# A change to a kernel

A Trainium2 kernel in raw Bass. Each change is traced through the code before it is run; then its result is given, and at the end why.

## The inputs

From the reference program:

~~~python
D_MODEL = 2048
BATCH = 1
SEQ = 256
DEPTH = 1
MLA_HEADS = 8
MLA_Q_RANK = 512
MLA_KV_RANK = 256
MLA_NOPE_DIM = 128
MLA_ROPE_DIM = 64
MLA_V_DIM = 128
MLA_QK_DIM = MLA_NOPE_DIM + MLA_ROPE_DIM
MLA_Q_BLOCK = 128
MOBA_HEADS = 8
MOBA_HEAD_DIM = 128
MOBA_BLOCK = 256
MOBA_TOPK = 3
MOBA_Q_CHUNK = 32
MLA_WIDTH = MLA_HEADS * MLA_V_DIM
MOBA_WIDTH = MOBA_HEADS * MOBA_HEAD_DIM
MIX_WIDTH = MLA_WIDTH + MOBA_WIDTH
IN_SPLITS = (MLA_Q_RANK, MLA_KV_RANK, MLA_ROPE_DIM, MOBA_WIDTH, MOBA_WIDTH, MOBA_WIDTH)
IN_PROJ_DIM = sum(IN_SPLITS)
FFN_DIM = 5632
ROPE_THETA = 10000.0
NORM_EPS = 1e-6
NEG_INF = -1e30
kernel_name = "hymba_mla_moba_macaron_block"
_drawn_inputs = setup_inputs
def setup_inputs(seed: int = 0) -> dict:
    key = jax.random.key(seed)
    ks = jax.random.split(key, 24)
    def w(k, fan_in, fan_out):
        return jax.random.normal(k, (DEPTH, fan_in, fan_out), jnp.float32) * fan_in ** -0.5
    def g(k, n):
        return 1.0 + 0.02 * jax.random.normal(k, (DEPTH, n), jnp.float32)
    return {
        "x": jax.random.normal(ks[0], (BATCH, SEQ, D_MODEL), jnp.float32),
        "ffn1_pre_g": g(ks[1], D_MODEL),
        "ffn1_w_gate": w(ks[2], D_MODEL, FFN_DIM),
        "ffn1_w_up": w(ks[3], D_MODEL, FFN_DIM),
        "ffn1_w_down": w(ks[4], FFN_DIM, D_MODEL),
        "ffn1_post_g": g(ks[5], D_MODEL),
        "mix_pre_g": g(ks[6], D_MODEL),
        "w_in": w(ks[7], D_MODEL, IN_PROJ_DIM),
        "mla_q_norm_g": g(ks[8], MLA_Q_RANK),
        "mla_kv_norm_g": g(ks[9], MLA_KV_RANK),
        "mla_w_uq": w(ks[10], MLA_Q_RANK, MLA_HEADS * MLA_QK_DIM),
        "mla_w_ukv": w(ks[11], MLA_KV_RANK, MLA_HEADS * (MLA_NOPE_DIM + MLA_V_DIM)),
        "mla_out_g": g(ks[12], MLA_WIDTH),
        "moba_out_g": g(ks[13], MOBA_WIDTH),
        "w_out": w(ks[14], MIX_WIDTH, D_MODEL),
        "mix_post_g": g(ks[15], D_MODEL),
        "ffn2_pre_g": g(ks[16], D_MODEL),
        "ffn2_w_gate": w(ks[17], D_MODEL, FFN_DIM),
        "ffn2_w_up": w(ks[18], D_MODEL, FFN_DIM),
        "ffn2_w_down": w(ks[19], FFN_DIM, D_MODEL),
        "ffn2_post_g": g(ks[20], D_MODEL),
    }
def setup_inputs(seed=0):
    import zlib
    import numpy as np
    out = dict(_drawn_inputs(seed))
    spreads = {}
    factors = {'ffn1_pre_g': 3.056,
     'ffn1_post_g': 4.423,
     'mla_q_norm_g': 6.387,
     'mla_kv_norm_g': 4.056,
     'mla_out_g': 22.667,
     'moba_out_g': 21.73,
     'mix_post_g': 10.629,
     'ffn2_pre_g': 19.875,
     'ffn2_post_g': 35.069}
    for name, (base, spread) in spreads.items():
        noise = np.random.default_rng([zlib.crc32(name.encode()), seed]).standard_normal(out[name].shape)
        drawn = base * np.exp(spread * noise) if base else spread * noise
        out[name] = __import__('jax').numpy.asarray(drawn.astype(out[name].dtype))
    for name, factor in factors.items():
        out[name] = (out[name] * factor).astype(out[name].dtype)
    return out
~~~

## The kernel

This version passes the check below. Parts that the changes do not touch are left out, as marked.

~~~python
from collections import namedtuple
from contextlib import ExitStack
import numpy as np
import concourse.bass as bass
from concourse import mybir
P = 128
TILES = 2
TOKENS = P * TILES
D = 2048
DC = D // P
FFN = 5632
FB = 256
N_FB = FFN // FB
FC = FFN // P
HEADS = 8
HD = 128
ROPE = 64
Q_RANK, KV_RANK = 512, 256
QC, KVC = Q_RANK // P, KV_RANK // P
BANK = 512
# ... lines 21 to 33 left out
IN_BLOCKS, UQ_BLOCKS, UKV_BLOCKS, OUT_BLOCKS = 8, 4, 4, 4
# ... lines 35 to 37 left out
DOWN1 = GU1 + 4 * N_FB
DP = 32
IN = DOWN1 + DP
UQ = IN + 4 * IN_BLOCKS
UKV = UQ + UQ_BLOCKS
OUT = UKV + UKV_BLOCKS
GU2 = OUT + 4 * OUT_BLOCKS
DOWN2 = GU2 + 4 * N_FB
# ... lines 46 to 57 left out
T_UQ = T_QK + 4
T_UKV = T_UQ + UQ_BLOCKS
T_GU2 = T_UKV + UKV_BLOCKS
K_GU1 = T_GU1
# ... lines 62 to 68 stand in the diff
ACT = mybir.ActivationFunctionType
F32 = mybir.dt.float32
F32R = mybir.dt.float32r
BF16 = mybir.dt.bfloat16
Piece = namedtuple("Piece", "index slot fills split")
PLAIN = 4
def fills_before(first):
    return first // RAW - (2 * (UNITS - 1) + DP // RAW) * (first >= IN)
def piece(first, i=0, step=0):
# ... lines 78 to 81 left out
def unit_behind(v):
    return unit_at(v.half + v.odd, 1 - v.odd)
def down_chunks(n):
    return 2 * D_CHUNKS + 2 * (n % HALF)
L1, L2, L3, L4 = range(PLAIN)
LAST_UNIT = unit_at((UNITS - 2) // 2, 1)
O_P3, O_P1, O_P7, O_P6, O_P2, O_P5, O_P4 = range(5, 12)
# ... lines 89 to 98 left out
D_GROUPS = 4
# ... lines 100 to 105 left out
def build_layer(nc, x, xT_in, stream, paired, gains, post_gains, rope, out):
    ctx = ExitStack()
    with ctx:
        def sb(name, shape, dt=F32, stack=ctx):
            return stack.enter_context(nc.sbuf_tensor(name, shape, dt))
        def sem(name):
            return ctx.enter_context(nc.semaphore(name))
# ... lines 113 to 150 left out
        with ExitStack() as s:
            hid_split = sb("hid_split", [P, 2, 2, 2, TOKENS], F32R, s)
# ... lines 153 to 156 left out
        with ExitStack() as s:
            sb("junk_at", [P, 2, 2, 2, TOKENS], F32, s)
            junk = sb("junk", [P, D], BF16, s)
# ... lines 160 to 170 left out
        with ExitStack() as s:
            scaled = sb("scaled", [P, TILES, D], F32, s)
# ... lines 173 to 181 left out
        gain_row = sb("gain_row", [P, D])
# ... lines 183 to 185 left out
        with ExitStack() as s:
            part1 = sb("part1", [P, TILES, BANK], F32, s)
            part0 = sb("part0", [P, TILES, BANK], F32, s)
        sumsq = sb("sumsq", [P, TILES, 4])
        var = sb("var", [P, 10, TILES])
# ... lines 191 to 201 left out
        banks = ctx.enter_context(nc.psum_tensor("banks", [P, 8, BANK], F32))
# ... lines 203 to 218 left out
        piece_used = sem("piece_used")
        tile0_done = sem("tile0_done")
        rows_ready = sem("rows_ready")
        quad_turned = sem("quad_turned")
        act_hi_ready = sem("act_hi_ready")
        act_ready = sem("act_ready")
        squared = sem("squared")
# ... lines 226 to 261 left out
        side_hi_ready = sem("side_hi_ready")
        side_ready = sem("side_ready")
        end_kept = sem("end_kept")
        end_step = sem("end_step")
# ... lines 266 to 271 stand in the diff
        last_var_ready = sem("last_var_ready")
        last_rs_ready = sem("last_rs_ready")
        scores_ready = sem("scores_ready")
        peaked = sem("peaked")
# ... lines 276 to 288 left out
        def tile_of(t):
            return slice(t * P, (t + 1) * P)
        def quarter(k):
            return slice(k * BANK, (k + 1) * BANK)
        def down_banks(half, t):
            return ((6, 0), (2, 4))[half][t]
# ... lines 295 to 336 left out
        def per_unit(stage, u, count, n):
            return u * count + (ffn(stage) * count * (UNITS - 1) - count + n)
# ... lines 339 to 383 left out
        def rs_of(job, t=TILES - 1):
# ... lines 385 to 387 left out
        def _(sp):
# ... lines 389 to 471 left out
            def load_down_stage(stage, gain_row_use):
# ... lines 473 to 477 left out
                for n in range(1, D_STEPS):
# ... lines 479 to 492 left out
                    last = group == D_GROUPS - 1
# ... lines 494 to 546 left out
            for t in range(TILES):
                for k in range(4):
                    sp.wait_ge(rows_ready, 24 + 4 * t + k + 1)
                    sp.dma_start(out_dram[:, t, quarter(k)], rows[:, t, quarter(k)]).then_inc(stored, 16)
            sp.wait_ge(stored, 16 * 4 * TILES)
        @block.gpsimd
        def _(pool):
# ... lines 554 to 562 left out
            steps, sums = [0], [0]
            def step(ins):
                ins.then_inc(var_ready, 1)
                steps[0] += 1
                pool.wait_ge(var_ready, steps[0])
            def inverse_rms(job, parts, width, factor, col=0):
                c = factor ** -2
                for n in range(parts):
                    for t in range(TILES):
                        sums[0] += 1
                        pool.wait_ge(squared, sums[0])
                        one = slice(t, t + 1)
                        if n == 0:
                            step(nc.gpsimd.tensor_scalar(var[:, job, one], sumsq[:, one, col], c / width, c * EPS,
                                                         ALU.mult, ALU.add))
# ... lines 578 to 583 stand in the diff
            def add_quads(stage, v):
                pool.wait_ge(sum_ready, per_unit(stage, v.u, 2, 1))
                nc.gpsimd.dma_start(quad_raw(R12), paired[bass.ds(quad_row(stage, v, R11), 1), :, :]
                                    .rearrange("o p n -> (o p) n"), accum_op=ALU.add).then_inc(sum1_landed, 16)
                pool.wait_ge(lo_ready, made(stage, v.u, O_P6))
                nc.gpsimd.dma_start(quad_raw(R11), paired[bass.ds(quad_row(stage, v, R21), 1), :, :]
                                    .rearrange("o p n -> (o p) n"), accum_op=ALU.add).then_inc(sum4_landed, 16)
# ... lines 591 to 616 left out
        def _(act):
# ... lines 618 to 633 left out
            def square(of, scratch, tile, col):
                if squares[0]:
                    act.wait_ge(squared, squares[0])
                nc.scalar.activation(scratch, of, ACT.Square, accum_out=sumsq[:, tile, col:col + 1])\
                  .then_inc(squared, 1)
                squares[0] += 1
            def gate(stage, b, parity):
                first, job = (B_GU1, R_PRE1) if stage == GU1 else (B_GU2, R_PRE2)
# ... lines 642 to 646 left out
            def plain_high(stage, v, k):
                if k == L1 and v.first:
                    free = stage + 7
                elif k == L1:
                    free = used(stage, v.u - 1, L3)
                elif k == L2 and v.first:
                    free = stage + 8
                elif k == L2:
                    free = used(stage, v.u - 1, L4)
                else:
                    free = used(stage, v.u, {L3: L1, L4: L2}[k])
                turn = plain_turn(v, k)
                act.wait_ge(plain_landed[turn], plain_fills(stage, v, k) * 16)
                act.wait_ge(piece_used, free)
                nc.scalar.activation(w_hi[:, turn, :], plain_raw(v, k), ACT.Copy).then_inc(hi_ready, 1)
            def operand_high(stage, v, op):
                if op in (O_P3, O_P1, O_P2):
                    q = OP_RAW[op]
                    act.wait_ge(pair_landed[q], v.u * 16 + 16 * ffn(stage) * QUAD_LOADS)
                if op == O_P3 and not v.first:
                    act.wait_ge(piece_used, used(stage, v.u - 1, O_P2))
                elif op == O_P1 and not v.first:
                    act.wait_ge(piece_used, used(stage, v.u - 1, O_P4))
                elif op == O_P7:
                    act.wait_ge(sum_ready, per_unit(stage, v.u, 2, 1))
                    act.wait_ge(op_used, per_unit(stage, v.u, 3, OP_COUNT[O_P1]))
                elif op == O_P6:
                    act.wait_ge(sum_ready, per_unit(stage, v.u, 2, 2))
                    act.wait_ge(op_used, per_unit(stage, v.u, 3, OP_COUNT[O_P3]))
                elif op == O_P5:
                    act.wait_ge(sum1_landed, per_unit(stage, v.u, 16, 16))
                    act.wait_ge(op_used, per_unit(stage, v.u, 3, OP_COUNT[O_P7]))
                elif op == O_P2:
                    act.wait_ge(piece_used, used(stage, v.u, O_P6))
                elif op == O_P4:
                    act.wait_ge(sum4_landed, per_unit(stage, v.u, 16, 16))
                    act.wait_ge(piece_used, used(stage, v.u, O_P5))
                nc.scalar.activation(op_hi[OP_SLOT[op]][:, :], op_raw(op), ACT.Copy)\
                  .then_inc(hi_ready if op in MADE else op_hi_ready, 1)
            def keep_part(stage, v, to, op):
                if op == O_P1 and not v.first:
                    act.wait_ge(taken, v.u * 4 + 2 * (B_GU1 if stage == GU1 else B_GU2))
                if op in USED:
                    act.wait_ge(piece_used, used(stage, v.u, op))
                else:
                    act.wait_ge(op_used, per_unit(stage, v.u, 3, OP_COUNT[op]))
                nc.scalar.copy(to, banks[:, OP_BANK[op], :]).then_inc(part_kept, 1)
# ... lines 694 to 698 left out
            def unit(stage, v, last=False):
                u = v.u
                if not v.first:
                    gate_mixed(stage, u * 2 - 1, part0, per_unit(stage, u - 1, 4, 3))
                operand_high(stage, v, O_P7)
                operand_high(stage, v, O_P6)
                plain_high(stage, v, L2)
                keep_part(stage, v, part0[:, 0, :], O_P1)
                plain_high(stage, v, L3)
                keep_hidden(stage, 1 if v.first else u * 2 - 2, u * 2 - 1)
                keep_part(stage, v, part1[:, 1, :], O_P7)
                operand_high(stage, v, O_P5)
                keep_part(stage, v, part0[:, 1, :], O_P6)
                operand_high(stage, v, O_P2)
                plain_high(stage, v, L4)
                keep_part(stage, v, part1[:, 0, :], O_P5)
                operand_high(stage, v, O_P4)
                if not last:
                    plain_high(stage, unit_behind(v), L1)
                gate_mixed(stage, u * 2, part1, per_unit(stage, u, 4, 1))
                if not last:
                    operand_high(stage, unit_behind(v), O_P3)
                keep_hidden(stage, u * 2 + 1, u * 2)
                if not last:
                    operand_high(stage, unit_behind(v), O_P1)
            def keep_hidden(stage, b, order):
                first = T_GU1 if stage == GU1 else T_GU2
                act.wait_ge(turned, order + (first + 1))
                nc.scalar.copy(hidT[:, bass.ds(2 * b, 2), :],
                               banks[:, 4, :].rearrange("p (c n) -> p c n", c=2)).then_inc(kept, 1)
# ... lines 729 to 793 left out
            def down_operand_high(gu_stage, stage, n):
                group, op = down_group(n), D_ORDER[n % len(D_ORDER)]
                if n == 0:
                    act.wait_ge(piece_used, used(gu_stage, LAST_UNIT.u, O_P4))
# ... lines 798 to 801 left out
                else:
                    act.wait_ge(down_sum_ready, down_sum(stage, group, {O_P7: 1, O_P5: 2, O_P6: 3, O_P4: 4}[op]))
                nc.scalar.activation(op_split_at(0), down_raw(op), ACT.Copy).then_inc(down_hi_ready, 1)
            def side_high(stage, group, k):
                if group == 0:
                    act.wait_ge(piece_used, stage)
# ... lines 808 to 820 left out
            def square_down(stage, half):
                done = (half + 1) * HALF
                for t in range(TILES):
                    if t == 0:
                        act.wait_ge(tile0_done, done + (DP + OUT_BLOCKS if stage == DOWN2 else 0))
                    else:
# ... lines 827 to 832 stand in the diff
                act.wait_ge(plain_landed[pc.split], 16 * (pc.fills + 1))
                for j in range(2):
                    cols = slice(j * D // 2, (j + 1) * D // 2)
                    nc.scalar.activation(w_hi[:, pc.split, cols], raw[:, pc.slot, cols], ACT.Copy)                      .then_inc(last_hi_ready, 1)
# ... lines 837 to 844 left out
            def down_proj(gu_stage, stage):
                take_pair_down(stage, 0)
                down_operand_high(gu_stage, stage, 0)
                side_high(stage, 0, SIDE_A11)
                take_pair_down(stage, 1)
                side_high(stage, 0, SIDE_SUMS)
                gate_mixed(gu_stage, N_FB - 1, part0, per_unit(gu_stage, UNITS - 1, 4, 3))
                for n in range(1, D_STEPS + 1):
                    half, i = (n - 1) // D_HALF, (n - 1) % D_HALF
                    ahead = HALF * half + i + 2
                    pc = down_piece_of(stage, ahead)
                    last = stage == DOWN2 and ahead == DP - 1
                    if not last:
                        take_high_down(pc)
                    if n < D_STEPS:
                        down_operand_high(gu_stage, stage, n)
                    if not last:
                        hid_high_down(pc, ahead)
                    group, op = down_group(n), D_ORDER[n % len(D_ORDER)]
                    if n == 2:
                        keep_hidden(gu_stage, N_FB - 2, N_FB - 1)
                    if op == O_P1 and n < D_STEPS:
                        side_high(stage, group, SIDE_SUMS)
                    elif op == O_P3:
                        side_high(stage, group, SIDE_REST)
                    elif op == O_P7 and group % 2:
                        keep_end(stage, half)
                    elif op == O_P4 and group < D_GROUPS - 1:
                        side_high(stage, group + 1, SIDE_A11)
                    if n == D_HALF:
                        take_pair_down(stage, HALF)
                        square_down(stage, 0)
                        take_pair_down(stage, HALF + 1)
# ... lines 878 to 1004 left out
            def square_out(n):
                for t in range(TILES):
                    if t == 0:
                        act.wait_ge(tile0_done, DP + n + 1)
                    else:
                        act.wait_ge(piece_used, OUT + 4 * n + 4)
                    square(result(n, t), junk[:, 0:BANK], t, n)
            def mix_out():
# ... lines 1013 to 1022 left out
                take_high(piece(GU2))
                square_out(OUT_BLOCKS - 1)
                take_high(piece(GU2 + 1))
            act.dma_start(gain[:, :], gains).then_inc(gains_landed, 16)
# ... lines 1027 to 1033 stand in the diff
            attention()
            mix_out()
            gate_up(GU2, 3)
            down_proj(GU2, DOWN2)
            take_high_last(down_piece_of(DOWN2, DP - 1))
            square_last()
        @block.vector
        def _(dve):
            def take_low(pc, width=PIECE):
                dve.wait_ge(hi_ready, pc.index + 1)
                nc.vector.tensor_tensor(w_lo[:, pc.split, 0:width], raw[:, pc.slot, 0:width],
                                        w_hi[:, pc.split, 0:width], ALU.subtract).then_inc(lo_ready, 1)
# ... lines 1046 to 1053 stand in the diff
                        out=act_split(turn, c)[1], in0=turned_chunk(turn, c),
                        scalar=gain[:, DC * turn + c:DC * turn + c + 1], in1=act_split(turn, c)[0], op0=ALU.mult, op1=ALU.subtract).then_inc(act_ready, 1)
            def multiply_hidden(stage, b, parity):
                turns, job, before = (T_GU1, R_PRE1, 0) if stage == GU1 else (T_GU2, R_PRE2, N_FB)
                if not (isinstance(b, int) and b == 0):
                    dve.wait_ge(turned, turns + b)
                for t in range(TILES):
                    dve.wait_ge(silu_ready, b * 2 + (2 * before + t + 1))
                    nc.vector.scalar_tensor_tensor(
                        out=hid[:, t, :], in0=result(parity, t)[:, FB:], scalar=rs[:, job, t:t + 1],
                        in1=silu[:, t, :], op0=ALU.mult, op1=ALU.mult).then_inc(taken, 1)
            def plain_low(stage, v, k):
                turn = plain_turn(v, k)
                dve.wait_ge(hi_ready, made(stage, v.u, k))
                nc.vector.tensor_tensor(w_lo[:, turn, :], plain_raw(v, k), w_hi[:, turn, :], ALU.subtract)\
                  .then_inc(lo_ready, 1)
            def operand_low(stage, v, op):
                if op in MADE:
                    dve.wait_ge(hi_ready, made(stage, v.u, op))
                else:
                    dve.wait_ge(op_hi_ready, per_unit(stage, v.u, 3, OP_COUNT[op]))
# ... lines 1075 to 1077 left out
            def sum3(stage, v):
                dve.wait_ge(pair_landed[R12], v.u * 16 + 16 * ffn(stage) * QUAD_LOADS)
                nc.vector.tensor_tensor(quad_raw(R22), quad_raw(R22), quad_raw(R12), ALU.add).then_inc(sum_ready, 1)
            def sum2(stage, v):
                dve.wait_ge(sum_ready, per_unit(stage, v.u, 2, 1))
                nc.vector.tensor_tensor(quad_raw(R11), quad_raw(R11), quad_raw(R22), ALU.add).then_inc(sum_ready, 1)
            def join_part(part, t, other, op=ALU.add):
                nc.vector.tensor_tensor(part[:, t, :], part[:, t, :], other, op).then_inc(parts_joined, 1)
            def mix_block(stage, u, part, bank, behind, joined, sign=ALU.add):
                job = R_PRE1 if stage == GU1 else R_PRE2
                dve.wait_ge(piece_used, used(stage, u, behind))
                dve.wait_ge(parts_joined, per_unit(stage, u, 4, joined))
                for t in range(TILES):
                    nc.vector.scalar_tensor_tensor(
                        out=part[:, t, :], in0=banks[:, bank + t, :], scalar=rs[:, job, t:t + 1],
                        in1=part[:, t, :], op0=ALU.mult, op1=sign).then_inc(block_mixed, 1)
            def multiply_mixed(stage, order, part, mixes):
                turns, before = (T_GU1, 0) if stage == GU1 else (T_GU2, N_FB)
                dve.wait_ge(turned, order + turns)
                for t in range(TILES):
                    dve.wait_ge(block_mixed, mixes + t)
                    dve.wait_ge(silu_ready, order * 2 + (2 * before + t + 1))
                    nc.vector.tensor_tensor(hid[:, t, :], part[:, t, FB:], silu[:, t, :], ALU.mult).then_inc(taken, 1)
            def unit(stage, v, last=False):
                u = v.u
                if not v.first:
                    mix_block(stage, u - 1, part0, 0, L4, 4)
                sum2(stage, v)
                if not v.first:
                    multiply_mixed(stage, u * 2 - 1, part0, per_unit(stage, u - 1, 4, 3))
                operand_low(stage, v, O_P7)
                operand_low(stage, v, O_P6)
                plain_low(stage, v, L2)
                plain_low(stage, v, L3)
                operand_low(stage, v, O_P5)
                operand_low(stage, v, O_P2)
                plain_low(stage, v, L4)
                dve.wait_ge(part_kept, per_unit(stage, u, 4, 4))
                join_part(part1, 1, part1[:, 0, :])
                dve.wait_ge(op_used, per_unit(stage, u, 3, OP_COUNT[O_P3]))
                join_part(part1, 0, banks[:, Y_BANK, :], ALU.subtract)
                operand_low(stage, v, O_P4)
                mix_block(stage, u, part1, 2, L2, 2, ALU.subtract)
                if not last:
                    plain_low(stage, unit_behind(v), L1)
                multiply_mixed(stage, u * 2, part1, per_unit(stage, u, 4, 1))
                dve.wait_ge(piece_used, used(stage, u, O_P2))
                join_part(part0, 0, banks[:, Y_BANK, :])
                if not last:
                    operand_low(stage, unit_behind(v), O_P3)
                dve.wait_ge(piece_used, used(stage, u, O_P4))
                join_part(part0, 1, banks[:, Z_BANK, :])
                if not last:
                    operand_low(stage, unit_behind(v), O_P1)
                    sum3(stage, unit_behind(v))
            def spread_rs(stage):
                job = R_PRE1 if stage == GU1 else R_PRE2
# ... lines 1135 to 1143 left out
            def norm_pairs(stage):
                dve.wait_ge(rs_turned, ffn(stage) + 1)
                dve.wait_ge(norm_step, 5 * ffn(stage) + 1)
                for a in range(PAIRS):
                    both = normed[:, a, :, :].rearrange("p (k t) n -> p k (t n)", k=2)
                    row = banks[:, X_BANK, 0:TOKENS].unsqueeze(1).to_broadcast([P, 2, TOKENS])
                    ins = nc.vector.tensor_tensor(both, both, row, ALU.mult)
# ... lines 1151 to 1174 left out
            def add_residual(job, turn, scale_last, following=None):
                def add(k, t):
                    if k == 0:
                        scale_last(t)
                        dve.wait_ge(rows_landed[t], 16 * 2)
                        dve.wait_ge(rs_ready, rs_of(job, t))
                        dve.wait_ge(y_scaled, scaled_parts[job] - 1 + t)
                    nc.vector.scalar_tensor_tensor(
                        out=rows[:, t, quarter(k)], in0=scaled[:, t, quarter(k)], scalar=rs[:, job, t:t + 1],
                        in1=rows[:, t, quarter(k)], op0=ALU.mult, op1=ALU.add).then_inc(rows_ready, 1)
                for k in range(4):
                    for t in range(TILES):
                        add(k, t)
                    if k >= 1:
                        if k == 3:
                            take_low(piece(following + 2))
                        turn_low(turn, k - 1)
                    if k == 1:
                        take_low(piece(following + 1))
                take_low(piece(following + 3))
                turn_low(turn, 3)
# ... lines 1196 to 1205 left out
            def finish():
                def add_part(t, n):
# ... lines 1208 to 1210 left out
                    nc.vector.tensor_scalar(var[:, R_POST2, t:t + 1], sumsq[:, t, 1 + n:2 + n], 4.0 / D,
                                            var[:, R_POST2, t:t + 1], ALU.mult, ALU.add).then_inc(last_var_ready, 1)
                    nc.vector.tensor_tensor(scaled[:, t, quarter(2 + n)], banks[:, down_banks(1, t) + n, :],
                                            gain_row[:, quarter(2 + n)], ALU.mult).then_inc(y_scaled, 1)
                def add(t, k):
                    nc.vector.scalar_tensor_tensor(
                        out=rows[:, t, quarter(k)], in0=scaled[:, t, quarter(k)], scalar=rs[:, R_POST2, t:t + 1],
                        in1=rows[:, t, quarter(k)], op0=ALU.mult, op1=ALU.add).then_inc(rows_ready, 1)
                dve.wait_ge(var_ready, VAR_STEPS)
                for t in range(TILES):
# ... lines 1221 to 1223 left out
                    dve.wait_ge(y_scaled, 8 + 2 * OUT_BLOCKS + 2 * t)
# ... lines 1225 to 1227 left out
            def gate_up(stage):
# ... lines 1229 to 1241 left out
                split_pairs(stage)
                v = unit_at(0, 0)
                dve.wait_ge(pair_ready, ffn(stage) + 1)
                operand_low(stage, v, O_P3)
                operand_low(stage, v, O_P1)
                plain_low(stage, v, L1)
                multiply_hidden(stage, 1, 1)
                sum3(stage, v)
                unit(stage, v)
                with dve.Fori(0, (UNITS - 3) // 2) as i:
                    unit(stage, unit_at(i, 1))
                    unit(stage, unit_at(i + 1, 0))
                unit(stage, LAST_UNIT, True)
            def take_low_down(pc):
                dve.wait_ge(hi_ready, pc.index + 1)
                nc.vector.tensor_tensor(w_lo[:, pc.split, :], raw[:, pc.slot, :], w_hi[:, pc.split, :],
                                        ALU.subtract).then_inc(lo_ready, 1)
            def hid_low_down(stage, pc, n):
                dve.wait_ge(hid_hi_ready, DP * down(stage) + n + 1)
                c = down_chunks(n)
                nc.vector.tensor_tensor(hid_split[:, pc.split, 1], hidT[:, c:c + 2, :],
                                        hid_split[:, pc.split, 0], ALU.subtract).then_inc(hid_lo_ready, 1)
# ... lines 1264 to 1286 left out
            def sum_sides(stage, group):
                hid_at, to = hid_pairs(group), side_sums(group)
                step = 3 * (D_GROUPS * down(stage) + group)
# ... lines 1290 to 1298 left out
            def side_low(stage, group, k):
                dve.wait_ge(side_hi_ready, side(stage, group, k))
                if k == SIDE_SUMS:
                    ins = nc.vector.tensor_tensor(sums_lo[:, :, :, :], side_sums(group)[:, :, :, :],
                                                  sums_hi[:, :, :, :], ALU.subtract)
                else:
                    ins = nc.vector.tensor_tensor(side_of(side_lo, k), hid_side(group, k), side_of(side_hi, k),
                                                  ALU.subtract)
                ins.then_inc(side_ready, 1)
            def end_sum(stage, half, to, bank_of, other, step):
                dve.wait_ge(end_step, 4 * (2 * down(stage) + half) + step)
# ... lines 1310 to 1312 left out
            def end_add(bank, k):
                nc.vector.tensor_tensor(banks[:, bank, :], banks[:, bank, :], end_part(k), ALU.add).then_inc(end_added, 1)
            def tiles_before(stage):
                return DP + OUT_BLOCKS if stage == DOWN2 else 0
            def end_first(stage, half):
                dve.wait_ge(end_kept, 2 * down(stage) + half + 1)
                dve.wait_ge(tile0_done, tiles_before(stage) + HALF * half + 13)
                end_add(down_banks(half, 0), 1)
            def end_second(stage, half):
# ... lines 1322 to 1326 left out
                dve.wait_ge(tile0_done, tiles_before(stage) + HALF * half + 14)
                end_add(down_banks(half, 0) + 1, 4)
            def end_third(stage, half):
# ... lines 1330 to 1333 left out
                dve.wait_ge(piece_used, stage + HALF * half + 14)
                end_add(down_banks(half, 1) + 1, 7)
                dve.wait_ge(down_used, down_step(stage, D_HALF * half + 13))
                end_add(down_banks(half, 1), 3)
            def scale_down(half, sums_before, t):
                cols = slice(half * D // 2, (half + 1) * D // 2)
                dve.wait_ge(squared, sums_before + t + 1)
# ... lines 1341 to 1346 stand in the diff
                take_both_down(stage, 0)
                mix_block(gu_stage, UNITS - 1, part0, 0, L4, 4)
                down_operand_low(stage, 0)
                side_low(stage, 0, SIDE_A11)
                take_both_down(stage, 1)
                side_low(stage, 0, SIDE_SUMS)
                multiply_mixed(gu_stage, N_FB - 1, part0, per_unit(gu_stage, UNITS - 1, 4, 3))
                for n in range(1, D_STEPS + 1):
# ... lines 1355 to 1357 left out
                    last = stage == DOWN2 and ahead == DP - 1
# ... lines 1359 to 1570 left out
            def take_low_half(pc, half, first_half=None):
# ... lines 1572 to 1576 left out
                ins = nc.vector.tensor_tensor(w_lo[:, pc.split, cols], raw[:, pc.slot, cols],
# ... lines 1578 to 1608 left out
            def mix_out():
# ... lines 1610 to 1618 left out
                for n in range(1, OUT_BLOCKS):
                    take_low(piece(OUT + 4 * n))
                    take_low(piece(OUT + 4 * n + 1))
                    for t in range(TILES):
                        scale_out(n - 1, t)
                    take_low(piece(OUT + 4 * n + 2))
# ... lines 1625 to 1631 stand in the diff
                if j < 3:
                    dve.wait_ge(chunk_hi_ready, j + 1)
                else:
                    dve.wait_ge(hi_ready, 1)
                nc.vector.tensor_tensor(w_lo[:, 0, quarter(j)], raw[:, 0, quarter(j)], w_hi[:, 0, quarter(j)],
# ... lines 1637 to 1648 left out
            turn_low(0, 2)
            take_low(piece(GU1 + 3))
            turn_low(0, 3)
# ... lines 1652 to 1665 stand in the diff
            def three_passes(out_ap, hi, lo, rhs_hi, rhs_lo, start, stop, chain=False):
                nc.tensor.matmul(out_ap, hi, rhs_hi, start=start, stop=False, skip_group_check=chain)
                nc.tensor.matmul(out_ap, hi, rhs_lo, start=False, stop=False, skip_group_check=chain)
                return nc.tensor.matmul(out_ap, lo, rhs_hi, start=False, stop=stop, skip_group_check=chain)
            def turn(n_turn, k):
                source = heads if n_turn == 2 else rows
                if n_turn != 2 and k >= 2:
                    pe.wait_ge(act_ready, DC * n_turn + 4 * (k - 1))
                if n_turn == 2 and k == 1:
                    pe.wait_ge(peaked, 2 * HEADS)
                if n_turn == 2 and k == 3:
                    pe.wait_ge(act_ready, DC * n_turn + 8)
# ... lines 1678 to 1725 left out
            def plain_product(stage, v, k):
# ... lines 1727 to 1742 left out
                mm.then_inc(piece_used, 1)
            def product(stage, v, op):
# ... lines 1745 to 1747 left out
                else:
                    pe.wait_ge(op_lo_ready, per_unit(stage, u, 3, OP_COUNT[op]))
                if op == O_P3 and v.first:
                    pe.wait_ge(pair_ready, ffn(stage) + 1)
                elif op == O_P3:
                    pe.wait_ge(parts_joined, per_unit(stage, u - 1, 4, 3))
                elif op == O_P1 and not v.first:
                    pe.wait_ge(part_kept, per_unit(stage, u - 1, 4, 4))
                elif op == O_P7 and not v.first:
                    pe.wait_ge(parts_joined, per_unit(stage, u - 1, 4, 4))
                elif op == O_P6:
                    pe.wait_ge(part_kept, per_unit(stage, u, 4, 1))
                elif op == O_P5:
                    pe.wait_ge(part_kept, per_unit(stage, u, 4, 3))
                elif op == O_P2:
                    pe.wait_ge(parts_joined, per_unit(stage, u, 4, 2))
                elif op == O_P4:
                    pe.wait_ge(part_kept, per_unit(stage, u, 4, 2))
                slot = OP_SLOT[op]
                fresh = op in (O_P1, O_P3, O_P2, O_P7)
                for a in range(PAIRS):
                    hi, lo = pair_act(op, a)
                    mm = three_passes(banks[:, OP_BANK[op], :], hi, lo, op_hi[slot][:, quarter(a)],
                                      op_lo[:, slot, quarter(a)], start=fresh and a == 0, stop=a == PAIRS - 1,
                                      chain=True)
                mm.then_inc(piece_used if op in USED else op_used, 1)
            def unit(stage, v):
                product(stage, v, O_P3)
                product(stage, v, O_P1)
                plain_product(stage, v, L1)
                turn_hidden(stage, v.u * 2 - 1)
                product(stage, v, O_P7)
                product(stage, v, O_P6)
                plain_product(stage, v, L2)
                product(stage, v, O_P5)
                plain_product(stage, v, L3)
                product(stage, v, O_P2)
                product(stage, v, O_P4)
                turn_hidden(stage, v.u * 2)
                plain_product(stage, v, L4)
# ... lines 1788 to 1793 left out
            def turn_hidden(stage, b):
                blocks, keeps = ((B_GU1, K_GU1) if stage == GU1 else (B_GU2, K_GU2))
                if not (isinstance(b, int) and b == 0):
                    pe.wait_ge(kept, b + keeps)
                pe.wait_ge(taken, b * 2 + (2 * blocks + 2))
                for c in range(2):
                    for t in range(TILES):
                        mm = nc.tensor.transpose(banks[:, 4, c * TOKENS + t * P:c * TOKENS + (t + 1) * P],
                                                 hid[:, t, tile_of(c)], ident[:, :])
                mm.then_inc(turned, 1)
# ... lines 1804 to 1817 left out
            def down_piece(stage, n, mixes=None):
                pc, half = down_piece_of(stage, n), n // HALF
                added = 4 * (2 * down(stage) + half)
                pe.wait_ge(hid_lo_ready, DP * down(stage) + n + 1)
                pe.wait_ge(lo_ready, pc.index + 1)
                rhs_hi, rhs_lo = cut(w_hi, pc.split, 2, D // 2), cut(w_lo, pc.split, 2, D // 2)
                for t in range(TILES):
                    b = down_banks(half, t)
                    if t and mixes is not None:
                        pe.wait_ge(block_mixed, mixes)
                    if n % HALF == 13 and t == 0:
# ... lines 1829 to 1834 stand in the diff
                        for lhs, rhs in ((hi, rhs_hi), (hi, rhs_lo), (lo, rhs_hi)):
                            for k in range(2):
                                mm = nc.tensor.matmul(banks[:, b + k, :], lhs, rhs[:, j, quarter(k)],
                                                      start=n % HALF == 0 and j == 0 and lhs is hi and rhs is rhs_hi,
                                                      stop=True, skip_group_check=True)
                    mm.then_inc(piece_used if t else tile0_done, 1)
            def down_product(gu_stage, stage, n):
# ... lines 1842 to 1846 left out
                if fresh and half and op in (O_P1, O_P5):
                    pe.wait_ge(y_scaled, (4 + 2 * OUT_BLOCKS if stage == DOWN2 else 0) + (1 if op == O_P1 else 2))
                if fresh and not half and op == O_P6:
                    pe.wait_ge(kept, (K_GU1 if gu_stage == GU1 else K_GU2) + N_FB)
                for a in range(D_PAIRS):
                    hi, lo = side_act(op, a)
# ... lines 1853 to 1855 left out
            def down_proj(gu_stage, stage):
                mixed = per_unit(gu_stage, UNITS - 1, 4, 4)
                pe.wait_ge(parts_joined, mixed)
                for half in range(2):
                    down_piece(stage, HALF * half, None if half else mixed)
                    for i in range(D_HALF):
                        down_product(gu_stage, stage, D_HALF * half + i)
                        n = HALF * half + i + 1
                        if not (stage == DOWN2 and n == DP - 2):
                            down_piece(stage, n)
                        if half == 0 and i == 0:
                            turn_hidden(gu_stage, N_FB - 1)
                    if not (stage == DOWN2 and half):
                        down_piece(stage, HALF * half + HALF - 1)
                if stage == DOWN2:
                    last_pieces(down_piece_of(stage, DP - 2), down_piece_of(stage, DP - 1))
            def last_pieces(before, last):
                def passes(pc, t, n, j):
                    rhs_hi, rhs_lo = cut(w_hi, pc.split, 2, D // 2), cut(w_lo, pc.split, 2, D // 2)
                    hi = hid_split[:, pc.split, 0, j, tile_of(t)]
                    lo = hid_split[:, pc.split, 1, j, tile_of(t)]
# ... lines 1877 to 1964 left out
            def latent_up():
                width = 2 * (HD + ROPE)
# ... lines 1967 to 2034 left out
            def out_piece(pc, i, n, n_turn=None):
                pe.wait_ge(lo_ready, pc.index + 1)
                rhs_hi, rhs_lo = cut(w_hi, pc.split, 4, BANK), cut(w_lo, pc.split, 4, BANK)
                def chunk(j, t):
                    c = 4 * i + j
                    hi, lo = act_split(2, c)
                    return three_passes(result(n, t), hi[:, tile_of(t)], lo[:, tile_of(t)],
                                        rhs_hi[:, j, :], rhs_lo[:, j, :], start=(c == 0), stop=(c == DC - 1))
                if i < 3:
                    for j in range(4):
                        if n_turn is not None:
                            pe.wait_ge(act_ready, DC * n_turn + 4 * i + j + 1)
                        for t in range(TILES):
                            mm = chunk(j, t)
                    mm.then_inc(piece_used, 1)
                else:
                    if n_turn is not None:
                        pe.wait_ge(act_ready, DC * (n_turn + 1))
                    for t in range(TILES):
                        for j in range(4):
                            mm = chunk(j, t)
                        mm.then_inc(piece_used if t else tile0_done, 1)
            def mix_out():
                pe.wait_ge(act_ready, 2 * DC + 4)
                out_piece(piece(OUT), 0, 0)
                turn(2, 2)
                out_piece(piece(OUT + 1), 1, 0, 2)
                turn(2, 3)
                for i in range(2, 4):
                    out_piece(piece(OUT + i), i, 0, 2)
# ... lines 2065 to 2071 stand in the diff
            for _ in range(WARM):
                nc.tensor.matmul(banks[:, 5, 0:P], mask[:, 0:P], mask[:, 0:P], start=True, stop=True)
            pe.wait_ge(consts_made, 1)
            gate_up(GU1, 0)
            down_proj(GU1, DOWN1)
# ... lines 2077 to 2082 left out
def rope_tables():
    parts = []
# ... lines 2085 to 2088 left out
    return np.concatenate(parts, axis=1).astype(np.float32)
def lay_out_weights(w):
    stream = np.zeros((PIECES, P, PIECE), np.float32)
    paired = np.zeros((8 * (UNITS - 1) + 8 * D_GROUPS, P, OPERAND), np.float32)
    def put(first, a):
        groups, cols, chunks, _, width = a.shape
# ... lines 2095 to 2101 left out
        both = np.concatenate([gate, up], axis=4)
# ... lines 2103 to 2157 left out
~~~

## The check

Each version is built for the chip and then run in the instruction-level simulator with its race detector on. The run must end, and the outputs must be finite and agree with the reference within bounds. A version can fail by a data race, a semaphore race, a deadlock, NaN or inf, wrong values, a read of memory that it has not written, or a refusal by the build. The simulator fills memory that was never written with NaN and refuses most reads of bytes that still belong to an earlier tile.

## Change 1, to the kernel above

~~~diff
--- before.py
+++ after.py
@@ -62,7 +62,7 @@
 K_QK, K_UQ, K_UKV, K_GU2 = T_QK - 1, T_UQ - 1, T_UKV - 1, T_GU2 - 1
 G_Q, G_KV = 4 * DC, 4 * DC + QC
 G_ROWS = 4 * DC + QC + KVC
-VAR_STEPS, LAST_SUMS = 2 * (1 + 2 + 1 + 1 + 1 + 1 + 1 + OUT_BLOCKS + 1 + 1), 28
+VAR_STEPS, LAST_SUMS = 1 + 2 * (1 + 2 + 1 + 1 + 1 + 1 + 1 + OUT_BLOCKS + 1 + 1), 29
 MOBA_TAB, MLA_TAB = 3 * HD // 2, 3 * ROPE // 2
 (R_PRE1, R_POST1, R_PRE_MIX, R_Q, R_KV, R_MOBA, R_MLA, R_POST_MIX, R_PRE2, R_POST2) = range(10)
 ALU = mybir.AluOpType
@@ -266,6 +266,7 @@
         end_added = sem("end_added")
         y_scaled = sem("y_scaled")
         last_bank_done = sem("last_bank_done")
+        near_bank_done = sem("near_bank_done")
         last_hid_ready = sem("last_hid_ready")
         last_hi_ready = sem("last_hi_ready")
         last_lo_ready = sem("last_lo_ready")
@@ -578,6 +579,11 @@
                         else:
                             step(nc.gpsimd.tensor_scalar(var[:, job, one], sumsq[:, one, n], c / width,
                                                          var[:, job, one], ALU.mult, ALU.add))
+                        if job == R_POST1 and n == parts - 1 and t == TILES - 1:
+                            sums[0] += 1
+                            pool.wait_ge(squared, sums[0])
+                            step(nc.gpsimd.tensor_scalar(var[:, job, one], sumsq[:, one, parts], c / width,
+                                                         var[:, job, one], ALU.mult, ALU.add))
                         if n == parts - 1 and job != R_POST2:
                             nc.gpsimd.tensor_tensor(rs[:, job, one], var[:, job, one], minus_half[:, one], ALU.pow)\
                               .then_inc(rs_ready, 1)
@@ -827,6 +833,14 @@
                         act.wait_ge(piece_used, stage + done)
                     b = down_banks(half, t)
                     square(banks[:, b:b + 2, :].rearrange("p b n -> p (b n)"), junk[:, 0:D // 2], t, half)
+            def square_end(stage):
+                act.wait_ge(tile0_done, DP)
+                b = down_banks(1, 0)
+                square(banks[:, b:b + 2, :].rearrange("p b n -> p (b n)"), junk[:, 0:D // 2], 0, 1)
+                act.wait_ge(near_bank_done, 1)
+                square(banks[:, down_banks(1, 1), :], junk[:, 0:BANK], 1, 1)
+                act.wait_ge(piece_used, stage + DP)
+                square(banks[:, down_banks(1, 1) + 1, :], junk[:, 0:BANK], 1, 2)
             def take_high_last(pc):
                 act.wait_ge(piece_used, pc.index - 1)
                 nc.scalar.copy(hid_split[:, pc.split, 0], hidT[:, FC - 2:FC, :]).then_inc(last_hid_ready, 1)
@@ -1027,7 +1041,7 @@
             gate_up(GU1, 0)
             down_proj(GU1, DOWN1)
             take_high(piece(IN))
-            square_down(DOWN1, 1)
+            square_end(DOWN1)
             take_high(piece(IN + 1))
             mix_in()
             latent_up()
@@ -1046,8 +1060,8 @@
             def turn_low(turn, k, chunks=range(4)):
                 for j in chunks:
                     c = 4 * k + j
-                    if turn == 0 and k == 0:
-                        dve.wait_ge(act_hi_ready, j + 1)
+                    if k == 0:
+                        dve.wait_ge(act_hi_ready, DC * turn + j + 1)
                     elif j % 2 == 0:
                         dve.wait_ge(act_hi_ready, DC * turn + c + 2)
                     nc.vector.scalar_tensor_tensor(
@@ -1341,6 +1355,11 @@
                 b = down_banks(half, t)
                 nc.vector.tensor_tensor(scaled[:, t, cols], banks[:, b:b + 2, :].rearrange("p b n -> p (b n)"),
                                         gain_row[:, cols], ALU.mult).then_inc(y_scaled, 1)
+            def scale_last_half(t):
+                dve.wait_ge(squared, 4 + 2 * t + 1)
+                b = down_banks(1, t)
+                nc.vector.tensor_tensor(scaled[:, t, D // 2:], banks[:, b:b + 2, :].rearrange("p b n -> p (b n)"),
+                                        gain_row[:, D // 2:], ALU.mult).then_inc(y_scaled, 1)
             def down_proj(gu_stage, stage, sums_before, gain_loads):
                 dve.wait_ge(piece_used, used(gu_stage, LAST_UNIT.u, O_P5))
                 sum_sides(stage, 0)
@@ -1625,7 +1644,7 @@
                     take_low(piece(OUT + 4 * n + 3))
                 take_low(piece(GU2))
             def scale_out(n, t):
-                dve.wait_ge(squared, 16 + 2 * n + t + 1)
+                dve.wait_ge(squared, 17 + 2 * n + t + 1)
                 nc.vector.tensor_tensor(scaled[:, t, quarter(n)], result(n, t), gain_row[:, quarter(n)],
                                         ALU.mult).then_inc(y_scaled, 1)
             for j in range(4):
@@ -1652,14 +1671,14 @@
             gate_up(GU1)
             down_proj(GU1, DOWN1, 2, 1)
             take_low(piece(IN))
-            add_residual(R_POST1, 1, lambda t: scale_down(1, 4, t), IN)
+            add_residual(R_POST1, 1, scale_last_half, IN)
             mix_in()
             latent_up()
             attention()
             mix_out()
             add_residual(R_POST_MIX, 3, lambda t: scale_out(OUT_BLOCKS - 1, t), GU2)
             gate_up(GU2)
-            down_proj(GU2, DOWN2, 26, 3)
+            down_proj(GU2, DOWN2, 27, 3)
             finish()
         @block.tensor
         def _(pe):
@@ -1829,6 +1848,16 @@
                         pe.wait_ge(end_added, added + 1)
                     if n % HALF == 14:
                         pe.wait_ge(end_added, added + (4 if t else 2))
+                    if stage == DOWN1 and n == DP - 1 and t:
+                        for k in range(2):
+                            for j in range(2):
+                                hi = hid_split[:, pc.split, 0, j, tile_of(t)]
+                                lo = hid_split[:, pc.split, 1, j, tile_of(t)]
+                                for lhs, rhs in ((hi, rhs_hi), (hi, rhs_lo), (lo, rhs_hi)):
+                                    mm = nc.tensor.matmul(banks[:, b + k, :], lhs, rhs[:, j, quarter(k)],
+                                                          start=False, stop=True, skip_group_check=True)
+                            mm.then_inc(piece_used if k else near_bank_done, 1)
+                        continue
                     for j in range(2):
                         hi = hid_split[:, pc.split, 0, j, tile_of(t)]
                         lo = hid_split[:, pc.split, 1, j, tile_of(t)]
@@ -2065,7 +2094,7 @@
                 for n in range(1, OUT_BLOCKS):
                     for i in range(4):
                         if i == 0 and n >= 2:
-                            pe.wait_ge(squared, 16 + 2 * (n - 1))
+                            pe.wait_ge(squared, 17 + 2 * (n - 1))
                             pe.wait_ge(y_scaled, 4 + 2 * (n - 1))
                         out_piece(piece(OUT + 4 * n + i), i, n)
             pe.wait_ge(mask_cleared, 1)
~~~

### Trace

1. The hunks in order.
 - Constants: `VAR_STEPS` and `LAST_SUMS` each grow by 1.
 - New semaphore `near_bank_done`.
 - Pool `inverse_rms`: one more step for `R_POST1`, reading `sumsq[:, 1, parts]` and writing `var`.
 - ACT `square_end`: squares banks 2-3, then bank 4, then bank 5, into `sumsq` columns 1, 1 and 2 with `junk` as scratch. It replaces `square_down(DOWN1, 1)`.
 - DVE `turn_low`: for k == 0 every turn waits per chunk on `act_hi_ready`.
 - DVE `scale_last_half`: reads banks 2-5 and writes `scaled`.
 - `scale_out`: 16 becomes 17.
 - `add_residual` callback replaced, and `down_proj(GU2, ..., 27, 3)`.
 - PE `down_piece`: for DOWN1's last piece, tile 1, matmuls run bank by bank.
 - PE `mix_out`: 16 becomes 17.

2. Count of `squared`. The input norm gives 1-2 and DOWN1 half 0 gives 3-4. `square_end` gives 5 (banks 2-3, tile 0), 6 (bank 4, tile 1, column 1) and 7 (bank 5, column 2). The old total here was 6. The five norms up to MLA add 10, so 16 before OUT becomes 17. OUT adds 8, giving 25, and `R_PRE2` adds 2, giving 27, which is the new argument. DOWN2 half 0 then reaches 29, which is `LAST_SUMS`. The printed constants agree. ACT itself counts through `squares[0]`, so `junk` is protected by `act.wait_ge(squared, squares[0])` before each square.

3. Pool. `R_POST1` has two parts, from the term 2 in `VAR_STEPS`. For n=0 it waits 3 and 4. For n=1, t=0 it waits 5 and then emits rs for tile 0. For n=1, t=1 it waits 6, reads column 1, waits 7, reads `sumsq[:, 1, 2]`, and only then emits `rs_ready`. Column 2 lies inside `sumsq` `[P, TILES, 4]` and is written by `square(..., 1, 2)` before increment 7. The factor is `c / width` with the old width, and the epsilon enters only at n=0. The sum over 512 + 512 columns equals the old sum over 1024. Each step waits its own `var_ready`. Steps were 28 and are 29, matching `VAR_STEPS`. `rs_ready` counts are unchanged, so `rs_of` still holds. The operands are all SBUF, which is legal for Pool.

4. Is column 2 overwritten too early? The next printed writer is `square_out(2)`. It follows the rows, which need `rs_ready` for tile 1, which follows the Pool read. This closes.

5. PE. For DOWN1, n=31: `down_banks(1, 0)` is 2 and `down_banks(1, 1)` is 4. The t=0 path is unchanged and increments `tile0_done` to 32. For t=1, k=0 covers j=0,1 and three products on bank 4, then increments `near_bank_done`. With k=1 the same runs on bank 5, then increments `piece_used`. The old start flag needed `n % HALF == 0`; 31 % 16 is 15, so `start=False` is the same. Per element the order of the six additions is also the same. `continue` skips only the old body. No `has_written` bit is cleared between. Counts of `piece_used` and `tile0_done` are unchanged.

6. Could ACT read bank 4 while PE writes bank 5? Yes, but the Trainium skill's PSUM page ties a collision to one bank and quadrant, so different banks are clean. Matmuls complete in program order, so the increment on the last bank-4 matmul covers the earlier ones. Bank 5 is read only after `act.wait_ge(piece_used, stage + DP)`. The DVE adds into banks 4 and 5 come before `pe.wait_ge(end_added, added + (4 if t else 2))` at n % HALF == 14, hence before this piece.

7. `scale_last_half`. t=0 waits 5, so ACT has left banks 2-3. t=1 waits 7, so ACT has left both 4 and 5. Waiting 6 would have overlapped ACT in bank 5; the formula `4 + 2 * t + 1` gives 7. The slice `D // 2:` has 1024 columns, equal to two banks. `y_scaled` still increments once per tile.

8. Deadlock. ACT's squares wait only on PE and on earlier squares. PE's last piece waits on `hid_lo_ready`, `lo_ready` and nothing new. ACT's `take_high(piece(IN))` stands in front of `square_end` as it stood before `square_down`. No cycle appears in the printed lines.

9. `scale_out` n=0 waits 18 and 19, the two OUT block 0 squares. In PE `mix_out`, n=2 waits 17 + 2 = 19, which covers the squares of block 0, the same relation as 16 + 2 = 18 before.

10. `turn_low` with k=0. In turn 1, j = 0..3 now wait 17, 18, 19, 20. Before, j=0 waited 18 and j=2 waited 20. Does each wait still cover the high part subtracted? If ACT increments once per chunk in order, count `DC * turn + j + 1` means chunk j is done; the pair waits `c + 2` and turn 0's `j + 1` both fit that order. The data dependence closes on it.

11. Can DVE at count 17 read `turned_chunk(1, 0)` while ACT reads chunk 1 in the same bank? A chunk is 256 fp32, so two could share a 2 KiB bank, and the same page lists an ACT read with a DVE read of one bank as a collision. The old pair wait excluded that. Turn 0 already ran per chunk for k=0 and passed, so either its four chunks share no bank or the overlap is not reported. Whether turns 1 to 3 use the same layout is in `turned_chunk`, which is left out, as is the ACT side. This stays open; no printed line establishes a shared bank.

12. Left-out waits on `squared` between DOWN1 and OUT cannot be checked. Every printed absolute count past 6 was moved by exactly one.

13. Weighing. Square, variance and bank counts all agree, and the split of the last piece keeps arithmetic and order. The riskiest new access that can be checked is ACT's read of bank 4 under PE's writes to bank 5, closed by `near_bank_done` and bank separation. The main residual risk is the relaxed waits of `turn_low` at j = 0 and j = 2 in turns 1 to 3, which would show as a PSUM bank conflict. The forecast is a pass, with B as the alternative.

Verdict before the run: it passes the check (chance of passing: 68 in 100).

### Result

The version failed with a data race.

~~~text
PsumBankConflict: PSUM bank conflict (core 0): DVE READ(banks) and the earlier Activation READ(banks) both use PSUM bank 6, partitions 0-31, and nothing orders them: the earlier instruction is Activation instruction #364 and engine DVE is only synchronized with Activation instructions through #363.
Prior Instruction I-1934 : ACT Activation out=[dt.float32r@act_hi_set+256:[[4096, 128], [1, 256]]] in=[dt.float32@banks_set+3328:[[4096, 128], [1, 256]], 0, dt.float32@gain_set+17:[[70, 128], [1, 1]], 0] func=ActivationFunctionType.Copy  update:S[act_hi_ready]++1
Current Instruction I-3978 : DVE TensorScalarPtr wait:S[act_hi_ready]>=17 out=[dt.float32r@act_lo_set:[[4096, 128], [1, 256]]] in=[dt.float32@banks_set+3072:[[4096, 128], [1, 256]], dt.float32@gain_set+16:[[70, 128], [1, 1]], dt.float32r@act_hi_set:[[4096, 128], [1, 256]]] op0=AluOpType.mult reverse0=False op1=AluOpType.subtract reverse1=False apply_transpose=False is_tensor_scalar_addr=False is_scalar_tensor_tensor=True is_tensor_tensor_scan=False negate_second_output=False  update:S[act_ready]++1
~~~

## Trying a fix

Step 11 raised this fault and left it open: `act_hi_ready>=17` admits the DVE read at `banks_set+3072` (chunk 16), while ACT's unordered #364 reads chunk 17 at `+3328`, both in bank 6. Turns after 0 need the pair wait back, count 18 here.

~~~diff
--- before.py
+++ after.py
@@ -1061,6 +1061,6 @@
                 for j in chunks:
                     c = 4 * k + j
-                    if k == 0:
-                        dve.wait_ge(act_hi_ready, DC * turn + j + 1)
+                    if turn == 0 and k == 0:
+                        dve.wait_ge(act_hi_ready, j + 1)
                     elif j % 2 == 0:
                         dve.wait_ge(act_hi_ready, DC * turn + c + 2)
~~~

In turn 1 the waits become 18 at j = 0 and 20 at j = 2, so ACT has finished both chunks of a bank before DVE reads either. Turns 2 and 3 get their pair waits back as well, and turn 0 is unchanged. The split squares, with 29 variance steps and 29 sums, stay. The remaining risk is a left-out wait on `squared` or a bank reuse after DOWN1 that the stop hid; the recounted totals make a pass likely. Chance of passing: 88 in 100.

The patched version passed the check.

The patched version passed, on no chip: ordering in turn 1 is restored and the fault cured. It gives up the per-chunk overlap in later turns; the split squares stay. The "chunk 16" and "chunk 17" named above are c = 0 and c = 1 of turn 1; 16 and 17 are their columns in `gain`. That j = 2 also pairs within a bank, and that turns 2 and 3 need the pair wait, rests on the left-out `turned_chunk`; no run tested either alone.

## Why change 1 failed

The deciding rule is the check's, and the Trainium skill's PSUM page agrees: two engines on one bank and quadrant collide, reads against reads included. Before the change the pair wait `DC * turn + c + 2` protected these lines, since it counts both copies of a pair. A run on a chip can go wrong when the reads overlap: `PSUM_COLLISION`, status 1004, and readers that mostly get wrong data.

The trace in hindsight. Step 10 is true as far as it goes: "The data dependence closes on it" tests only whether chunk j's high part was written, which is not enough for a PSUM read. Step 11 then asked the right question, but ended with "no printed line establishes a shared bank", and step 13 forecast a pass in spite of it.

The definition of `turned_chunk` is not printed, yet the removed condition was evidence. The surviving `elif j % 2 == 0` branch waits for `c + 2`, one count more than chunk c's own data needs, and skips odd j. That is the shape of a guard for a pair sharing a bank. `turn == 0` was an exception to it, so step 11's appeal to turn 0 said nothing about turn 1, which the old code treated differently.

Recounted, the other numbers hold: `VAR_STEPS` 29, the `squared` totals 7, 17, 25, 27 and 29, and banks 4 and 5 in the split piece. The patched version keeps all of them and passes.

To carry over. When a change lowers or drops a semaphore wait before a PSUM access, check which other engine may still be in that bank and quadrant, reads included, besides whether the needed data exists. A wait that counts one more than its data needs may be a bank guard.
